# A change to a kernel

A Trainium2 kernel in raw Bass. Each change is traced through the code before it is run; then its result is given, and at the end why.

## The inputs

From the reference program:

~~~python
D_MODEL = 1024
BATCH = 1
SEQ = 256
DEPTH = 1
SSM_HEADS = 16
SSM_HEAD_DIM = 64
SSM_WIDTH = SSM_HEADS * SSM_HEAD_DIM
SSM_GROUPS = 2
SSM_STATE = 128
CONV_WIDTH = 4
CHUNK = 128
CONV_DIM = SSM_WIDTH + 2 * SSM_GROUPS * SSM_STATE
ATT_HEADS = 16
ATT_HEAD_DIM = 64
ATT_WIDTH = ATT_HEADS * ATT_HEAD_DIM
Q_BLOCK = 128
MIX_WIDTH = SSM_WIDTH + ATT_WIDTH
D_FF = 4 * D_MODEL
SPLITS = [SSM_WIDTH,
          SSM_WIDTH + CONV_DIM,
          SSM_WIDTH + CONV_DIM + SSM_HEADS,
          SSM_WIDTH + CONV_DIM + SSM_HEADS + ATT_WIDTH,
          SSM_WIDTH + CONV_DIM + SSM_HEADS + 2 * ATT_WIDTH,
          SSM_WIDTH + CONV_DIM + SSM_HEADS + 3 * ATT_WIDTH]
IN_COLS = SPLITS[-1] + ATT_HEADS
DEEPNORM_ALPHA = (2.0 * DEPTH) ** 0.25
DEEPNORM_BETA = (8.0 * DEPTH) ** -0.25
LN_EPS = 1e-5
RMS_EPS = 1e-5
DEPTH_2 = 2
N_MIXERS = 4
N_MEM = 256
EPS = 1e-6
NEG = -1e30
D_FF_2 = ((8 * D_MODEL // 3 + 255) // 256) * 256
POOL_WINDOWS = (2, 4, 8, 16)
NSA_HEADS = 16
def setup_inputs(seed=0):
    out = dict(first_inputs(seed))
    for name, value in second_inputs(seed + 1).items():
        if name != "x":
            out[name + "_2"] = value
    return out
def setup_inputs(seed=0):
    import zlib
    import numpy as np
    out = dict(_drawn_inputs(seed))
    spreads = {}
    factors = {'b_ada': 3.237,
     'conv_b': 8.0,
     'ssm_norm_w': 3.103,
     'attn_norm_w': 3.121,
     'ln1_b': 5.349,
     'ln2_b': 5.633,
     'ffn1_norm_2': 5.324,
     'mix_norm_2': 3.997,
     'xattn_norm_2': 8.0,
     'mem_norm_2': 8.0,
     'ffn2_norm_2': 6.377,
     'pool_b_2': 3.204,
     'nsa_cmp_pos_2': 2.68,
     'final_norm_2': 2.804}
    for name, (base, spread) in spreads.items():
        noise = np.random.default_rng([zlib.crc32(name.encode()), seed]).standard_normal(out[name].shape)
        drawn = base * np.exp(spread * noise) if base else spread * noise
        out[name] = __import__('jax').numpy.asarray(drawn.astype(out[name].dtype))
    for name, factor in factors.items():
        out[name] = (out[name] * factor).astype(out[name].dtype)
    return out
~~~

## The kernel

This version passes the check below. Parts that the changes do not touch are left out, as marked.

~~~python
from contextlib import ExitStack
import concourse.bass as bass
from concourse import mybir
F32 = mybir.dt.float32
F32R = mybir.dt.float32r
ACT = mybir.ActivationFunctionType
ALU = mybir.AluOpType
AX = mybir.AxisListType
P = 128
S = 256
D = 1024
KC = D // P
H = 16
HD = 64
# ... lines 15 to 20 stand in the diff
RING = 4
SLOT = 2048
AHEAD = 2
NEG = -1e30
ALPHA = 2.0 ** 0.25
EPS1, EPS2 = 1e-5, 1e-6
_WIDTHS = [("b_ada", 48), ("conv_w", 48), ("conv_b", 12), ("ssm_w", 8), ("attn_w", 8),
           ("ln1_g", 8), ("ln1_b", 8), ("ln2_g", 8), ("ln2_b", 8), ("ffn1", 16), ("mix", 16),
           ("xattn", 16), ("mem", 16), ("ffn2", 16), ("pool_b", 8), ("pool_s", 8), ("final", 8),
           ("pos_k", 16), ("pos_v", 16), ("w2k", 256), ("w2v", 128)]
COL, NPAR = {}, 0
# ... lines 32 to 37 left out
STAGES = ([("adaA", 8, SLOT, False), ("z", 4, SLOT, True), ("xbc", 6, SLOT, True), ("dtf", 1, 256, True),
           ("adaB", 16, SLOT, False), ("q", 4, SLOT, True), ("k", 4, SLOT, True), ("v", 4, SLOT, True),
           ("wout", 8, SLOT, True), ("ffin", 16, SLOT, True), ("ffout", 16, SLOT, True)]
          + _FFN(0, 1) + [("pool", 1, SLOT, True)] + _XATTN(0) + _FFN(0, 2)
          + _FFN(1, 1) + [("nq", 4, SLOT, True), ("nkc", 1, SLOT, True), ("nvc", 1, SLOT, True),
                          ("nks", 1, SLOT, True), ("nkw", 1, SLOT, True), ("nvs", 1, SLOT, True),
# ... lines 44 to 50 stand in the diff
            {"hi": 8, "lo": 8, "sq": 8, "acc": 8, "mean": 1, "root": 1}),
    "ffn": ([("ffin", 16), ("f1in0", 22), ("f2in0", 22), ("f1in1", 22), ("f2in1", 22)],
            {k: None for k in ("sg", "h", "hi", "lo")}),
    "mix": ([("ssmt", 1), ("foxt", 1), ("xa0t", 1), ("nsat", 1), ("xa1t", 1)],
            {"y": 1, "tr": 4, "tev": 4, "hi": 8, "lo": 8}),
# ... lines 56 to 71 left out
        self.n0, self.m0, self.j0 = n0, m0, j0
# ... lines 73 to 83 left out
def build(nc, w, xT_d, memT_d, par_d, rows_d, cond_d, out_d):
# ... lines 85 to 88 left out
    with ctx:
        def sb(name, shape, dt=F32, stack=ctx):
            return stack.enter_context(nc.sbuf_tensor(name, shape, dt))
# ... lines 92 to 97 left out
        X = sb("X", [P, KC, S])
# ... lines 99 to 103 left out
        ident = sb("ident", [P, P])
        U = sb("U", [P, P])
        SG = sb("SG", [P, S])
        mask = sb("mask", [P, S])
# ... lines 108 to 119 left out
        icnt = sb("icnt", [P, 4, 16])
        pool_bs = sb("pool_bs", [P, KC])
        nmax = sb("nmax", [P, 96])
        ssum = sb("ssum", [P, 96])
        mtmp = sb("mtmp", [P, 2, S])
# ... lines 125 to 131 stand in the diff
        lf = sb("lf", [P, 2, H])
        a_t = sb("a_t", [P, 2, H])
        negA = sb("negA", [P, H])
        dend = sb("dend", [P, H])
        dout = sb("dout", [P, H])
        rtok = sb("rtok", [P, 2])
        rtoks = sb("rtoks", [P, 2])
        rs = sb("rs", [P, 8])
        def place(name, shape, dt, kib):
            with ExitStack() as a:
                if kib:
                    sb(f"pad_{name}", [P, int(kib * 256)], F32, a)
                return sb(name, shape, dt, a)
        gu = [place(f"gu{b}", [P, 2, S], F32, 2 * b) for b in range(2)]
        sg = [place(f"sg{b}", [P, 2 * S], F32, 4 + 2 * b) for b in range(2)]
        hb = [place(f"hb{b}", [P, 2 * S], F32, 8 + 2 * b) for b in range(2)]
        Lm = [place(f"Lm{b}", [P, S], F32, b) for b in range(2)]
        Pr = [place(f"Pr{b}", [P, S], F32, 2 + b) for b in range(2)]
        PT = [place(f"PT{b}", [P, 2, P], F32, 4 + b) for b in range(2)]
        RB = [place(f"RB{b}", [P, 384], F32, 6 + 1.5 * b) for b in range(2)]
        Ot = place("Ot", [P, 512], F32, 9)
# ... lines 153 to 159 stand in the diff
        T8 = place("T8", [P, KC, S], F32, 64)
        AO = place("AO", [P, 2, D], F32, 72)
        CX = place("CX", [P, 12, S + 4], F32, 0)
        Zs = place("Zs", [P, 2, D], F32, 16)
        XsT = place("XsT", [P, 2, D], F32, 24)
        XB = place("XB", [P, 12, S], F32, 32)
        STt = place("STt", [P, 2, 512], F32, 44)
        xc = place("xc", [P, 2, D], F32, 48)
        Y = place("Y", [P, 2, D], F32, 56)
        BT = place("BT", [P, 2, P], F32, 72)
        xce = place("xce", [P, D], F32, 68)
        cond = place("cond", [P, D], F32, 74)
        qT = place("qT", [P, KC, S], F32, 16)
        kT = place("kT", [P, KC, S], F32, 24)
        V = place("V", [P, 2, D], F32, 48)
        ksd = place("ksd", [P, G_KV, S], F32, 24)
        kwd = place("kwd", [P, G_KV, S], F32, 28)
        vs = place("vs", [P, 2, 256], F32, 48)
        vw = place("vw", [P, 2, 256], F32, 50)
        Z = place("Z", [P, G_KV, S], F32, 52)
# ... lines 180 to 185 stand in the diff
        def pb(name):
            return ctx.enter_context(nc.psum_tensor(name, [P, 512], F32))
        G = [pb(f"G{b}") for b in range(2)]
        L = [pb(f"L{b}") for b in range(2)]
        T = [pb(f"T{b}") for b in range(2)]
        O = [pb(f"O{b}") for b in range(2)]
        sems = {}
        def q(name):
            key = SHARED[name][0] if name in SHARED else name.replace(".", "_")
            if key not in sems:
                sems[key] = sem(key)
            return sems[key]
        def nth(name, count):
            return (SHARED[name][1] if name in SHARED else 0) + count
# ... lines 200 to 209 left out
        def bc(ap, shape):
            return ap.broadcast_to(shape)
# ... lines 212 to 217 left out
                self.eng.wait_ge(self.sem, self.n)
        def taken(eng, j, i=0, groups=4):
            eng.wait_ge(s_ev[j % 2], j // 2 + 1 + i * (groups // 2))
        def all_taken(eng, j):
            for back in (1, 2):
# ... lines 223 to 228 stand in the diff
            sp.dma_start(cond[:], cond_d).then_inc(q("cond_in"), 16)
            sp.dma_start(memN[:], memT_d).then_inc(q("mem_in"), 16)
            users = [(s.split, (s.m0 if s.split else s.n0 - s.m0) + k) for s in order for k in range(s.slots)]
            def load(s, slot, i=0):
# ... lines 233 to 240 left out
            for s in order:
# ... lines 242 to 249 left out
                for slot in rest:
                    load(s, slot)
                    if s.n0 == 0 and slot == 1:
                        sp.dma_start(par[:], par_d).then_inc(s_par, 16)
                        sp.dma_start(rows[:], rows_d).then_inc(s_par, 16)
                        sp.dma_start(X[:], xT_d).then_inc(s_in, 16)
# ... lines 256 to 260 left out
        def _(pe):
            mm = nc.tensor.matmul
# ... lines 263 to 270 left out
            def gemm_a(s, slot, j, x_h, x_l, kn=KC, nf=2, k0=0, start=True, stop=True, cols=S,
                       ready=None, i=0, groups=4):
# ... lines 273 to 276 left out
                for f in range(nf):
                    for k in range(kn):
                        if ready and f == 0:
                            pe.wait_ge(q(ready), nth(ready, k + 1))
# ... lines 281 to 284 left out
            def gemm_b(s, slot, j, x_h, x_l, width=256, ready=None, k0=0):
# ... lines 286 to 289 left out
                for t in range(2):
                    for k in range(KC):
                        if ready and t == 0:
                            pe.wait_ge(q(ready), nth(ready, k + 1))
# ... lines 294 to 320 left out
            def attention(name, heads, hd, keys, qk, pv):
                units = [(h, t) for h in range(heads) for t in range(2)]
                per = 512 // hd
                for step in range(len(units) + 2):
                    if step < len(units):
                        h, t = units[step]
                        if step >= 2:
                            pe.wait_ge(q(name + ".l"), nth(name + ".l", step - 1))
                        qk(h, t, L[step % 2]).then_inc(q(name + ".qk"), 1)
                    if 1 <= step <= len(units):
                        u = step - 1
                        h, t = units[u]
                        nk = keys(t)
                        pe.wait_ge(q(name + ".p"), nth(name + ".p", u + 1))
                        if u >= 2:
                            pe.wait_ge(q(name + ".pt"), nth(name + ".pt", u - 1))
                        for c in range((nk + P - 1) // P):
                            w_ = min(P, nk - c * P)
                            last = nc.tensor.transpose(T[u % 2][0:w_, c * P:(c + 1) * P],
                                                       Pr[u % 2][:, c * P:c * P + w_], ident[:])
                        last.then_inc(q(name + ".tp"), 1)
                    if step >= 2:
                        u = step - 2
                        h, t = units[u]
                        nk = keys(t)
                        pe.wait_ge(q(name + ".pt"), nth(name + ".pt", u + 1))
                        half = h // per
                        if half and h % per == 0:
                            pe.wait_ge(q(name + ".o"), nth(name + ".o", 2 * (half - 1) + t + 1))
                        nch = (nk + P - 1) // P
                        for c in range(nch):
                            w_ = min(P, nk - c * P)
                            last = mm(O[t][:, (h % per) * hd:(h % per + 1) * hd], PT[u % 2][0:w_, c, :],
                                      pv(h, c), start=c == 0, stop=c == nch - 1)
                        last.then_inc(q(name + ".pv"), 1)
# ... lines 356 to 365 left out
            mm(L[1][:, H:2 * H], U[:], a_t[:, 1, :], start=True, stop=True).then_inc(q("ssm.cs"), 1)
# ... lines 367 to 385 left out
            for g in range(2):
                pe.wait_ge(q("ssm.xt"), 3 + g)
                mm(T[g][:, :], BT[:, g, :], xce[:, g * 512:(g + 1) * 512], start=True, stop=True).then_inc(q("ssm.state"), 1)
            for g in range(2):
                pe.wait_ge(q("ssm.st"), g + 1)
                mm(L[g][:, :], XB[:, 10 + g, P:2 * P], STt[:, g, :], start=True, stop=True).then_inc(q("ssm.off"), 1)
# ... lines 392 to 418 left out
            def qk_fox(h, t, bank):
                half = slice((h % 2) * HD, (h % 2 + 1) * HD)
                if t == 0:
                    pe.wait_ge(q("fox.rb"), h + 1)
# ... lines 423 to 450 left out
            def ffn_out(s, hidden, chunks, per_slot):
                kn = chunks // 2
                def tile_of(g, i=0, first=False):
                    for part in range(2):
                        if first:
                            pe.wait_ge(q(hidden), nth(hidden, (part + 1) * kn // per_slot))
# ... lines 457 to 471 left out
            def xattn(l, before):
                name = f"xa{l}"
                j = {x: st[f"x{x}{l}"].j0 for x in "kvqo"}
                for slot in range(4):
                    gemm_a(st[f"xk{l}"], slot, j["k"] + slot, hid_hi, hid_lo, k0=8,
                           ready=f"mem{l}.lo" if slot == 0 else None)
                for slot in range(4):
                    gemm_b(st[f"xv{l}"], slot, j["v"] + slot, hid_hi, hid_lo, k0=8)
                for slot in range(4):
                    gemm_a(st[f"xq{l}"], slot, j["q"] + slot, x_hi, x_lo,
                           ready=before + ".lo" if slot == 0 else None)
# ... lines 483 to 485 left out
                def qk(h, t, bank):
# ... lines 487 to 492 left out
                for slot in range(4):
                    gemm_a(st[f"xo{l}"], slot, j["o"] + slot, hid_hi, hid_lo,
                           ready=name + "t.lo" if slot == 0 else None)
# ... lines 496 to 499 left out
            for g in range(4):
# ... lines 501 to 505 left out
                for f in range(2):
                    for k in range(2):
                        last = mm3(G[j % 2][:, f * S:(f + 1) * S], wh[:, g, k, f, :], wl[:, g, k, f, :],
                                   x_hi[:, 2 * g + k, :], x_lo[:, 2 * g + k, :], k == 0, k == 1)
                last.then_inc(q("pmix.mm") if g < 3 else s_mm, 1)
# ... lines 511 to 513 left out
            for slot in range(4):
                gemm_a(st["nq"], slot, st["nq"].j0 + slot, x_hi, x_lo,
                       ready="f1out1.lo" if slot == 0 else None)
                if slot == 0:
                    mean("f1out1", L[0], by_token=True)
# ... lines 519 to 522 left out
            for b, name in enumerate(("cmpk", "cmpv")):
                pe.wait_ge(q("nsa.bk"), b + 1)
                for slot in range(2):
                    gemm_a(st[name], slot, st[name].j0 + slot, bk_hi[b], bk_lo[b], kn=16, nf=1, cols=60)
            w2k = par[:, COL["w2k"]:COL["w2k"] + 256].rearrange("p (k c) -> p k c", k=2)
# ... lines 528 to 551 stand in the diff
            attention("nw", H, HD, lambda t: P * (t + 1), qk_nsa(lambda hf, g, t: kwd[hf, g, 0:P * (t + 1)]),
                      lambda h, c: vw[:, c, (h // 4) * HD:(h // 4 + 1) * HD])
            transposes("nsat", AO)
            for slot in range(4):
                gemm_a(st["no"], slot, st["no"].j0 + slot, hid_hi, hid_lo,
                       ready="nsat.lo" if slot == 0 else None)
            xattn(1, "no")
            ffn(1, 2, "xo1")
            mean("f2out1", L[0])
        @block.scalar
        def _(act):
            act_ = nc.scalar.activation
            own = Chain(act, "act_own")
            at = [0]
            def split(s, slot, i=0):
                n = s.n0 + slot
                act.wait_ge(s_load[n % RING], 16 * (n // RING + 1) + 16 * i)
                act_(w_hi[n % RING][:, 0:s.size], raw[n % RING][:, 0:s.size], ACT.Copy).then_inc(s_hi, 1)
# ... lines 570 to 575 left out
            def root(name, bank, eps, event=".mean", count=1, out=Rs[:]):
                act.wait_ge(q(name + event), nth(name + event, count))
                act_(out, bank, ACT.Sqrt, bias=eps[:]).then_inc(q(name + ".root"), 1)
            def copies(s, outs, func=ACT.Copy, scale=1.0):
                for slot in range(s.slots):
                    splits_to(s.m0 + slot + AHEAD)
                    result(s, slot)
                    act_(outs(slot), tiles2(G[(s.j0 + slot) % 2]), func, scale=scale).then_inc(s_ev[(s.j0 + slot) % 2], 1)
            def row_squares(name, src, junk):
                act.wait_ge(q(name + ".in"), nth(name + ".in", 1))
                for t in range(2):
                    act_(junk, src[:, t, :], ACT.Square, accum_out=rtok[:, t:t + 1]).then_inc(q(name + ".ss"), 1)
                    act.wait_ge(q(name + ".ss"), nth(name + ".ss", t + 1))
                act_(rtoks[:], rtok[:], ACT.Sqrt, bias=eps1[:], scale=1.0 / D).then_inc(q(name + ".root"), 1)
# ... lines 590 to 596 left out
            def attention(name, heads, keys, base):
                for u in range(2 * heads):
                    h, t = divmod(u, 2)
                    act.wait_ge(q(name + ".l"), nth(name + ".l", u + 1))
                    if u >= 2:
                        act.wait_ge(q(name + ".tp"), nth(name + ".tp", u - 1))
                    nk, col = keys(t), base + t * heads + h
                    act_(Pr[u % 2][:, 0:nk], Lm[u % 2][:, 0:nk], ACT.Exp, bias=nmax[:, col:col + 1], scale=-1.0,
                         accum_out=ssum[:, col:col + 1]).then_inc(q(name + ".p"), 1)
            def hi_and_squares(name, ft, gain, squares=True):
                if gain:
                    act_(x_hi[:, ft, :], X[:, ft, :], ACT.Copy, scale=pc(*gain(ft))).then_inc(q(name + ".hi"), 1)
                if squares:
                    act_(T8[:, ft, :], X[:, ft, :], ACT.Square).then_inc(q(name + ".sq"), 1)
# ... lines 611 to 617 left out
            def ffn_in(s, before, width, chunks):
                def slot_(slot, i=0):
                    j = s.j0 + slot
                    if chunks == 2:
                        result(s, slot, i)
                        act_(sg[slot % 2][:, :], G[j % 2][:, :], ACT.Relu).then_inc(s_ev[j % 2], 1)
                    else:
                        taken(act, j, i)
                        act_(sg[slot % 2][:, 0:S], gu[slot % 2][:, 0, :], ACT.Silu).then_inc(q(s.name + ".sg"), 1)
                    act.wait_ge(q(s.name + ".h"), nth(s.name + ".h", slot + 1 + i * RING))
                    c0 = chunks * slot + i * (chunks * RING)
                    act_(hid_hi[:, bass.ds(c0, chunks), :], hb[slot % 2][:, 0:width].rearrange("p (k c) -> p k c", k=chunks),
                         ACT.Copy).then_inc(q(s.name + ".hi"), 1)
# ... lines 631 to 645 left out
            act_(cond[:], cond[:], ACT.Silu).then_inc(q("cact"), 1)
            act.wait_ge(q("mem_in"), 16)
            act_(T8[:], memN[:], ACT.Square).then_inc(q("mem.sq"), 1)
# ... lines 649 to 652 left out
            for ft in range(KC):
                act.wait_ge(q("h0.t"), ft + 1)
                act_(x_hi[:, ft, :], T8[:, ft, :], ACT.Copy).then_inc(q("h0.hi"), 1)
            copies(st["z"], lambda k: Zs[:, :, k * 256:(k + 1) * 256], ACT.Silu)
            s = st["xbc"]
            def conv_silu(ft):
                act.wait_ge(q("ssm.cv"), ft + 1)
                act_(XB[:, ft, :], XB[:, ft, :], ACT.Silu).then_inc(q("ssm.conv"), 1)
# ... lines 661 to 673 left out
            act_(tok["e"][:], tok["mag"][:], ACT.Exp, scale=-1.0).then_inc(q("ssm.exp"), 1)
            act_(negA[:], rows[:, 32:48], ACT.Exp).then_inc(q("ssm.exp"), 1)
            act.wait_ge(q("ssm.cs"), 1)
            act_(dend[:], L[1][:, 0:H], ACT.Exp).then_inc(q("ssm.ex"), 1)
            act_(dout[:], L[1][:, H:2 * H], ACT.Exp).then_inc(q("ssm.ex"), 1)
            for b in range(4):
                t, fh = divmod(b, 2)
                act.wait_ge(q("ssm.xtr"), b + 1)
                act_(XsT[:, t, fh * 512:(fh + 1) * 512], T[b % 2][:, :], ACT.Copy).then_inc(q("ssm.xt"), 1)
            act.wait_ge(q("ssm.bt"), 1)
            act_(BT[:], L[0][:, 0:S].rearrange("p (g c) -> p g c", g=2), ACT.Copy).then_inc(q("ssm.bts"), 1)
            for g in range(2):
                act.wait_ge(q("ssm.state"), g + 1)
                act_(STt[:, g, :], T[g][:, :], ACT.Copy).then_inc(q("ssm.st"), 1)
            for u in range(8):
# ... lines 689 to 691 left out
                act_(E[u % 2][:], T[u % 2][:, :].rearrange("p (k c) -> p k c", k=4), ACT.Exp).then_inc(q("ssm.e"), 1)
# ... lines 693 to 701 left out
            def layer_norm(name, s, lng, lnb, after, per):
                act_(X[:], X[:], ACT.Copy, scale=ALPHA).then_inc(q(name + ".ax"), 1)
# ... lines 704 to 706 left out
                act_(T8[:], X[:], ACT.Square).then_inc(q(name + ".sq8"), 1)
# ... lines 708 to 714 left out
            def after1(ft):
                act.wait_ge(q("ln1.t"), ft + 1)
                act_(x_hi[:, ft, :], T8[:, ft, :], ACT.Copy).then_inc(q("ln1.hi"), 1)
# ... lines 718 to 738 left out
            for g in range(4):
                act.wait_ge(q("pmix.p"), g + 1)
                src = (wa, wb)[g % 2]
                act_(x_hi[:, 2 * g:2 * g + 2, :], src[:, 2 * g:2 * g + 2, :], ACT.Copy).then_inc(q("pmix.hi"), 1)
# ... lines 743 to 749 left out
            root("f1out1", L[0][:, 0:S], eps2)
            root("f1out1", T[0][:, 0:2], eps2, count=2, out=RTs[:])
            for slot in range(1, 4):
                splits_to(st["nq"].m0 + slot + AHEAD)
            for b, name in enumerate(("nkc", "nvc")):
                splits_to(st[name].m0 + AHEAD)
                act.wait_ge(q("nsa.blk"), b + 1)
                act_(bk_hi[b][:], bk[:].rearrange("p j g n -> p j (g n)"), ACT.Copy).then_inc(q("nsa.bkh"), 1)
            splits_to(st["nks"].m0 + AHEAD)
            splits_to(st["nkw"].m0 + AHEAD)
            for name, out in (("nvs", vs), ("nvw", vw)):
# ... lines 761 to 763 left out
                if name == "nvs":
                    act.wait_ge(q("nsa.rt"), 1)
                for t in range(2):
                    last = act_(out[:, t, :], G[s.j0 % 2][:, t * 256:(t + 1) * 256], ACT.Copy, scale=RT[:, t:t + 1])
# ... lines 768 to 771 left out
            for t in range(2):
                last = act_(gates[:, t, :], G[s.j0 % 2][:, t * 48:(t + 1) * 48], ACT.Sigmoid, scale=RT[:, t:t + 1])
            last.then_inc(s_ev[s.j0 % 2], 1)
            for b, name in enumerate(("cmpk", "cmpv")):
                s = st[name]
# ... lines 777 to 789 stand in the diff
            residual("no", st["no"], lambda ft: ("xattn", 8 + ft), 2, 1)
            xattn(1, "no")
            ffn_in(st["f2in1"], "xo1", 256, 1)
            residual("f2out1", st["f2out1"], None, 1, 2)
            root("f2out1", L[0][:, 0:S], eps2)
        @block.vector
        def _(dve):
# ... lines 797 to 799 left out
            def split(s, slot, i=0):
                b = (s.n0 + slot) % RING
                dve.wait_ge(s_hi, s.m0 + slot + 1 + i * RING)
                v.tensor_tensor(w_lo[b][:, 0:s.size], raw[b][:, 0:s.size], w_hi[b][:, 0:s.size].bitcast(F32),
                                ALU.subtract).then_inc(s_lo, 1)
# ... lines 805 to 813 left out
            def inverse(name):
                dve.wait_ge(q(name + ".root"), nth(name + ".root", 1))
                own(v.reciprocal(R[:], Rs[:]))
# ... lines 817 to 822 left out
            def features_lo(name, chunk0, gain=None):
                for b in range(4):
                    dve.wait_ge(q(name + ".hi"), nth(name + ".hi", 2 * b + 2))
                    for f in range(2):
                        ft = 2 * b + f
                        v.scalar_tensor_tensor(hid_lo[:, chunk0 + ft, :], T[b % 2][:, f * S:(f + 1) * S],
                                               pc(gain, ft) if gain else 1.0, hid_hi[:, chunk0 + ft, :].bitcast(F32),
                                               ALU.mult, ALU.subtract).then_inc(q(name + ".lo"), 1)
                    dve.wait_ge(q(name + ".lo"), nth(name + ".lo", 2 * b + 2))
                    dve.nop().then_inc(q(name + ".tev"), 1)
            def attention(name, heads, hd, keys, masks, base, take):
                units = [(h, t) for h in range(heads) for t in range(2)]
                per = 512 // hd
                for step in range(len(units) + 2):
                    if step < len(units):
                        h, t = units[step]
                        nk, col = keys(t), base + t * heads + h
                        dve.wait_ge(q(name + ".qk"), nth(name + ".qk", step + 1))
                        if step >= 2:
                            dve.wait_ge(q(name + ".p"), nth(name + ".p", step - 1))
                        v.tensor_tensor_reduce(out=Lm[step % 2][:, 0:nk], in0=L[step % 2][:, 0:nk], in1=masks(t),
                                               scale=-1.0, scalar=3e38, op0=ALU.add, op1=ALU.min,
                                               accum_out=nmax[:, col:col + 1]).then_inc(q(name + ".l"), 1)
                    if 1 <= step <= len(units):
                        u = step - 1
                        h, t = units[u]
                        nk = keys(t)
                        rows_, nch = min(nk, P), (nk + P - 1) // P
                        dve.wait_ge(q(name + ".tp"), nth(name + ".tp", u + 1))
                        if u >= 2:
                            dve.wait_ge(q(name + ".pv"), nth(name + ".pv", u - 1))
                        v.tensor_copy(PT[u % 2][0:rows_, 0:nch, :],
                                      T[u % 2][0:rows_, 0:nch * P].rearrange("p (c n) -> p c n", c=nch))\
                            .then_inc(q(name + ".pt"), 1)
                    if step >= 3 and (step - 1) % (2 * per) == 0:
                        half = (step - 1) // (2 * per) - 1
                        for t in range(2):
                            dve.wait_ge(q(name + ".pv"), nth(name + ".pv", 2 * per * (half + 1) - 1 + t))
                            cols = slice(base + t * heads + half * per, base + t * heads + (half + 1) * per)
                            own(v.reciprocal(rs[:, 0:per], ssum[:, cols]))
                            take(half, t)
                            dve.wait_ge(q(name + ".o"), nth(name + ".o", 2 * half + t + 1))
            def out_view(half, t):
                return AO[:, t, half * 512:(half + 1) * 512]
# ... lines 867 to 873 left out
            def residual(name, s, nf, per, factor, gain):
                def lo(ft):
                    dve.wait_ge(q(name + ".hi"), nth(name + ".hi", ft + 1))
                    v.scalar_tensor_tensor(x_lo[:, ft, :], X[:, ft, :], pc(*gain(ft)), x_hi[:, ft, :].bitcast(F32),
                                           ALU.mult, ALU.subtract).then_inc(q(name + ".lo"), 1)
                for g in range(KC // nf):
                    j = s.j0 + g
                    if s.name == "pool":
                        if g < 3:
                            dve.wait_ge(q("pmix.mm"), g + 1)
# ... lines 884 to 961 left out
            for ft in range(KC + 1):
                if ft < KC:
                    v.tensor_scalar(T8[:, ft, :], X[:, ft, :], mod1[:, 8 + ft:9 + ft], mod[:, ft:ft + 1],
                                    ALU.mult, ALU.add).then_inc(q("h0.t"), 1)
                if ft:
                    dve.wait_ge(q("h0.hi"), ft)
                    v.tensor_tensor(x_lo[:, ft - 1, :], T8[:, ft - 1, :], x_hi[:, ft - 1, :].bitcast(F32),
                                    ALU.subtract).then_inc(q("h0.lo"), 1)
# ... lines 970 to 988 left out
            t32 = lambda c0: bc(rows[:, c0:c0 + 32].unsqueeze(1), [P, 2, 32])
            v.tensor_tensor(tok["v"][:], G[s.j0 % 2][:, 0:64].rearrange("p (t c) -> p t c", t=2), t32(0), ALU.add)\
# ... lines 991 to 994 left out
            own(v.tensor_scalar(tok["den"][:], tok["e"][:], 2.0, None, ALU.add))
            own(v.reciprocal(tok["y"][:], tok["den"][:]))
            own(v.tensor_tensor(tok["y"][:], tok["y"][:], tok["e"][:], ALU.mult))
            own(v.tensor_tensor(tok["y2"][:], tok["y"][:], tok["y"][:], ALU.mult))
            own(v.tensor_scalar(tok["poly"][:], tok["y2"][:], 2.0 / 17, 2.0 / 15, ALU.mult, ALU.add))
            for k in (13, 11, 9, 7, 5, 3, 1):
                own(v.tensor_tensor(tok["poly"][:], tok["poly"][:], tok["y2"][:], ALU.mult))
                own(v.tensor_scalar(tok["poly"][:], tok["poly"][:], 2.0 / k, None, ALU.add))
            own(v.tensor_tensor(tok["poly"][:], tok["poly"][:], tok["y"][:], ALU.mult))
            own(v.scalar_tensor_tensor(tok["sp"][:], tok["v"][:], 0.0, tok["poly"][:], ALU.max, ALU.add))
# ... lines 1005 to 1007 left out
            v.tensor_tensor(a_t[:], dt_t[:], bc(negA[:].unsqueeze(1), [P, 2, H]), ALU.mult).then_inc(q("ssm.a"), 1)
            ada_b = iter(range(st["adaB"].slots))
            def modulations(count):
                for _ in range(count):
# ... lines 1012 to 1018 stand in the diff
                own(v.tensor_tensor(h8(xc[:, t, fh * 512:(fh + 1) * 512]), h8(XsT[:, t, fh * 512:(fh + 1) * 512]),
                                    heads8(dt_t[:, t, 8 * fh:8 * fh + 8]), ALU.mult))
            dve.wait_ge(q("ssm.ex"), 2)
            v.tensor_tensor(xce[:].rearrange("p (h d) -> p h d", h=H), xc[:, 0, :].rearrange("p (h d) -> p h d", h=H),
                            bc(dend[:].unsqueeze(2), [P, H, HD]), ALU.mult).then_inc(q("ssm.xce"), 1)
            modulations(1)
            dve.wait_ge(q("ssm.cb"), 1)
            v.tensor_tensor(CB[:], O[0][:, :].rearrange("p (k c) -> p k c", k=4), bc(U[:].unsqueeze(1), [P, 4, P]),
                            ALU.mult).then_inc(q("ssm.cbm"), 1)
            dve.wait_ge(q("ssm.cbm"), 1)
            for u in range(9):
                if u < 8:
                    dve.wait_ge(q("ssm.e"), u + 1)
                    v.tensor_tensor(E[u % 2][:], E[u % 2][:], bc(CB[:, u // 2, :].unsqueeze(1), [P, 4, P]), ALU.mult)\
                        .then_inc(q("ssm.sc"), 1)
                    modulations(1)
                if u and u % 2 == 0:
                    c, g = divmod(u // 2 - 1, 2)
                    cols = slice(g * 512, (g + 1) * 512)
# ... lines 1038 to 1040 left out
                    v.tensor_tensor(Y[:, c, cols], O[g][:, :], Y[:, c, cols], ALU.add).then_inc(q("ssm.yo"), 1)
# ... lines 1042 to 1058 left out
            dve.wait_ge(q("fox.o"), nth("fox.o", 4))
# ... lines 1060 to 1062 left out
            def layer_norm(name, s, gate0, per):
                dve.wait_ge(q(name + ".ax"), nth(name + ".ax", 1))
                for g in range(KC):
# ... lines 1066 to 1068 left out
                    v.scalar_tensor_tensor(X[:, g, :], G[j % 2][:, 0:S], mod1[:, gate0 + g:gate0 + g + 1], X[:, g, :],
                                           ALU.mult, ALU.add).then_inc(s_ev[j % 2], 1)
# ... lines 1071 to 1075 left out
                v.tensor_tensor(X[:], X[:], bc(R[:].unsqueeze(1), [P, KC, S]), ALU.mult).then_inc(q(name + ".xn"), 1)
            layer_norm("wout", st["wout"], 16, 1)
            for ft in range(KC + 1):
                if ft < KC:
                    dve.wait_ge(q("wout.xf"), ft + 1)
                    v.tensor_scalar(T8[:, ft, :], X[:, ft, :], mod1[:, 32 + ft:33 + ft], mod[:, 24 + ft:25 + ft],
                                    ALU.mult, ALU.add).then_inc(q("ln1.t"), 1)
                if ft:
                    dve.wait_ge(q("ln1.hi"), nth("ln1.hi", ft))
                    v.tensor_tensor(x_lo[:, ft - 1, :], T8[:, ft - 1, :], x_hi[:, ft - 1, :].bitcast(F32),
                                    ALU.subtract).then_inc(q("ln1.lo"), 1)
            ffn_in(st["ffin"], None, 512, 2)
            layer_norm("ffout", st["ffout"], 40, 2)
            for ft in range(KC):
                dve.wait_ge(q("ln2.hi"), nth("ln2.hi", ft + 1))
                v.scalar_tensor_tensor(x_lo[:, ft, :], X[:, ft, :], pc("ffn1", ft), x_hi[:, ft, :].bitcast(F32),
                                       ALU.mult, ALU.subtract).then_inc(q("ln2.lo"), 1)
            def scaled_queries(s, scale, before):
                for slot in range(4):
# ... lines 1095 to 1099 left out
                    v.scalar_tensor_tensor(qT[:, 2 * slot:2 * slot + 2, :], tiles2(G[j % 2]), scale,
                                           bc(R[:].unsqueeze(1), [P, 2, S]), ALU.mult, ALU.mult).then_inc(s_ev[j % 2], 1)
# ... lines 1102 to 1125 left out
            for g, dst in enumerate((wa, wb, wa, wb)):
# ... lines 1127 to 1129 left out
                v.scalar_tensor_tensor(dst[:, c, 16:S], dst[:, c, 16:S], 1.0 / (2 << g), T8[:, c, 16:S],
                                       ALU.mult, ALU.subtract).then_inc(q("pmix.p"), 1)
# ... lines 1132 to 1147 left out
            v.reciprocal(RT[:], RTs[:]).then_inc(q("nsa.rt"), 1)
            def both_halves(s, dst, shift):
                result(s, 0)
                src = tiles2(G[s.j0 % 2])
                for half in range(2):
                    for to in range(2):
                        d_ = shift * to
                        a_, b_ = slice(half * 64, half * 64 + 64), slice(to * 64, to * 64 + 64)
                        last = v.tensor_tensor(dst[b_, half:G_KV:2, 0:S - d_], src[a_, :, d_:S],
                                               bc(R[a_, d_:S].unsqueeze(1), [64, 2, S - d_]), ALU.mult)
                last.then_inc(s_ev[s.j0 % 2], 1)
            for b, name in enumerate(("nkc", "nvc")):
# ... lines 1160 to 1165 left out
                for hj in range(2):
                    last = v.tensor_tensor(bk[:, 8 * hj:8 * hj + 8], Zr[:, 0:16:2, :, hj:hj + NCMP],
                                           bc(par[:, pos + 8 * hj:pos + 8 * hj + 8].unsqueeze(2).unsqueeze(3),
                                              [P, 8, G_KV, NCMP]), ALU.add)
                last.then_inc(q("nsa.blk"), 1)
                dve.wait_ge(q("nsa.bkh"), b + 1)
                v.tensor_tensor(bk_lo[b][:], bk[:].rearrange("p j g n -> p j (g n)"), bk_hi[b][:].bitcast(F32),
                                ALU.subtract).then_inc(q("nsa.bk"), 1)
            for name, dst in (("nks", ksd), ("nkw", kwd)):
                splits_to(st[name].m0 + AHEAD)
                both_halves(st[name], dst, 0)
            for name in ("nvs", "nvw", "ng", "cmpk", "cmpv"):
                splits_over(st[name])
            def gated_take(name, branch):
# ... lines 1180 to 1196 stand in the diff
            features_lo("nsat", 0)
            residual("no", st["no"], 2, 1, 1.0, lambda ft: ("xattn", 8 + ft))
            xattn(1, "no")
            ffn_in(st["f2in1"], "xo1", 256, 1)
            residual("f2out1", st["f2out1"], 1, 2, 0.5, None)
            inverse("f2out1")
            for ft in range(KC):
                v.scalar_tensor_tensor(T8[:, ft, :], X[:, ft, :], pc("final", ft), R[:], ALU.mult, ALU.mult)\
                    .then_inc(q("final"), 1)
        @block.gpsimd
        def _(pool):
            g_ = nc.gpsimd
            own = Chain(pool, "pool_own")
            def select(out, pattern, cm, op, fill, base=0):
# ... lines 1211 to 1217 stand in the diff
            select(U[:], [[1, P]], -1, ALU.is_ge, 0.0)
            select(SG[:, P:2 * P], [[-1, P]], 1, ALU.is_gt, 0.0)
            select(mask[:, P:2 * P], [[-1, P]], 1, ALU.is_ge, NEG)
# ... lines 1221 to 1226 stand in the diff
            own(last)
            g_.nop().then_inc(q("consts"), 1)
            own(g_.memset(CX[:, :, 0:3], 0.0))
            g_.nop().then_inc(q("ssm.pad"), 1)
            pool.wait_ge(q("ssm.a"), 1)
            for u in range(8):
# ... lines 1233 to 1235 left out
                g_.tensor_tensor(AS[u % 2][:], bc(SG[:, P:2 * P].unsqueeze(1), [P, 4, P]),
                                 bc(a_t[:, c, 8 * g + 4 * hq:8 * g + 4 * hq + 4].unsqueeze(2), [P, 4, P]), ALU.mult)\
                    .then_inc(q("ssm.as"), 1)
                if u == 1:
                    pool.wait_ge(q("ssm.xt"), 4)
                    for t in range(2):
                        last = g_.tensor_tensor(Y[:, t, :].rearrange("p (h d) -> p h d", h=H),
                                                XsT[:, t, :].rearrange("p (h d) -> p h d", h=H),
                                                bc(rows[:, 48:64].unsqueeze(2), [P, H, HD]), ALU.mult)
                    last.then_inc(q("ssm.dx"), 1)
            pool.wait_ge(q("ssmt.y"), nth("ssmt.y", 1))
            for h in range(H):
                if h >= 2:
                    pool.wait_ge(q("fox.qk"), nth("fox.qk", 2 * h - 2))
                g_.tensor_scalar(RB[h % 2][:, 0:P], SG[:, P:2 * P], lf[:, 0, h:h + 1], None, ALU.mult)
                g_.tensor_scalar(RB[h % 2][:, P:3 * P], SG[:, :], lf[:, 1, h:h + 1], None, ALU.mult)\
                    .then_inc(q("fox.rb"), 1)
# ... lines 1253 to 1263 left out
            def mem(l):
                for ft in range(KC):
                    own(g_.tensor_scalar(mtmp[:, ft % 2, :], memN[:, ft, :], pc("mem", 8 * l + ft), None, ALU.mult))
                    own(g_.tensor_copy(hid_hi[:, 8 + ft, :], mtmp[:, ft % 2, :]))
                    g_.tensor_tensor(hid_lo[:, 8 + ft, :], mtmp[:, ft % 2, :], hid_hi[:, 8 + ft, :].bitcast(F32),
                                     ALU.subtract).then_inc(q(f"mem{l}.lo"), 1)
# ... lines 1270 to 1307 left out
def lay_out(x):
# ... lines 1309 to 1328 left out
    nsa = g("nsa_w_in_2")[0]
# ... lines 1330 to 1337 left out
    w2k = np.transpose(w2[0], (1, 0, 2))
# ... lines 1339 to 1371 left out
~~~

## The check

Each version is built for the chip and then run in the instruction-level simulator with its race detector on. The run must end, and the outputs must be finite and agree with the reference within bounds. A version can fail by a data race, a semaphore race, a deadlock, NaN or inf, wrong values, a read of memory that it has not written, or a refusal by the build. The simulator fills memory that was never written with NaN and refuses most reads of bytes that still belong to an earlier tile. The race detector takes semaphore waits and drains, with what follows from them, as order. Queue order serves between TensorE's matmuls and transposes, except in the row-tile case below; on another engine it does not order a compute instruction's write after an earlier compute instruction's read, whatever the distance. It also counts as data races, when nothing orders them, two engines on one PSUM bank and 32-partition quadrant, reads included; two matmuls from different row tiles of one tiling mode into one bank and quadrant; and two Pool instructions in which different Q7 cores both read or both write the same 16 partitions, the cores being counted from each operand's start partition. A wait on an engine's compute instruction covers its earlier compute instructions. Most reads of SBUF or PSUM bytes last written under another tensor's name are refused, padding included.

## Change 1, to the kernel above

~~~diff
--- before.py
+++ after.py
@@ -15,6 +15,7 @@
 XH = 4
 G_KV = 4
 NCMP = (S - 32) // 16 + 1
+HB = 8 * NCMP
 CMP_J = 16
 HID1 = 4 * D // P
 HID2 = 22
@@ -44,7 +45,7 @@
                           ("nvw", 1, SLOT, True), ("ng", 1, 384, True), ("cmpk", 2, SLOT, True),
                           ("cmpv", 2, SLOT, True), ("no", 4, SLOT, True)] + _XATTN(1) + _FFN(1, 2))
 _FAMILIES = {
-    "att": ([("fox", 32), ("xa0", 8), ("nc", 32), ("ns", 32), ("nw", 32), ("xa1", 8)],
+    "att": ([("fox", 32), ("xa0", 8), ("ns", 32), ("nw", 32), ("xa1", 8)],
             {k: None for k in ("qk", "l", "p", "tp", "pt", "pv")} | {"o": 4}),
     "res": ([("wout", 1), ("ln1", 1), ("ffout", 1), ("ln2", 1), ("f1out0", 1), ("pool", 1), ("xo0", 1),
              ("f2out0", 1), ("f1out1", 1), ("no", 1), ("xo1", 1), ("f2out1", 1)],
@@ -125,7 +126,8 @@
         vis = sb("vis", [P, 1])
         cmask = sb("cmask", [P, 2, NCMP])
         KC_T = sb("KC_T", [P, G_KV, NCMP])
-        VC = sb("VC", [NCMP, G_KV, HD])
+        own_rows = sb("own_rows", [P, 8])
+        wc = sb("wc", [P, 2, H])
         gates = sb("gates", [P, 2, 48])
         tok = {n: sb("tok_" + n, [P, 2, 32]) for n in ("v", "mag", "e", "den", "y", "y2", "poly", "sp")}
         dt_t = sb("dt_t", [P, 2, H])
@@ -153,7 +155,7 @@
         AS = [place(f"AS{b}", [P, 4, P], F32, 2 * b) for b in range(2)]
         E = [place(f"E{b}", [P, 4, P], F32, 4 + 2 * b) for b in range(2)]
         CB = place("CB", [P, 4, P], F32, 8)
-        HG = [place(f"HG{b}", [P, 2, 60], F32, 10 + 0.5 * b) for b in range(2)]
+        HG = place("HG", [P, 2, 60], F32, 10)
         work_space = sb("work_space", [P, 12 * 256])
         hid_hi = place("hid_hi", [P, 32, S], F32R, 0)
         hid_lo = place("hid_lo", [P, 32, S], F32R, 32)
@@ -180,6 +182,9 @@
         bk = place("bk", [P, CMP_J, G_KV, NCMP], F32, 56)
         bk_hi = [place(f"bk_hi{b}", [P, CMP_J, 60], F32R, 60 + 8 * b) for b in range(2)]
         bk_lo = [place(f"bk_lo{b}", [P, CMP_J, 60], F32R, 64 + 8 * b) for b in range(2)]
+        LC = place("LC", [P, 2, H * NCMP], F32, 52)
+        HX = place("HX", [P, 2, HB], F32, 54)
+        VB = place("VB", [P, 512], F32, 56)
         wa = place("wa", [P, KC, S], F32, 16)
         wb = place("wb", [P, KC, S], F32, 24)
         arena = sb("arena", [P, 80 * 256])
@@ -223,6 +228,8 @@
                 taken(eng, j - back)
         def tiles2(bank):
             return bank[:, :].rearrange("p (f c) -> p f c", f=2)
+        def h8(ap):
+            return ap.rearrange("p (h d) -> p h d", h=8)
         block = ctx.enter_context(nc.Block())
         @block.sync
         def _(sp):
@@ -528,24 +535,37 @@
             w2v = par[:, COL["w2v"]:COL["w2v"] + 128].rearrange("p (k c) -> p k c", k=2)
             all_taken(pe, st["cmpv"].j0)
             for k in range(2):
-                last = mm(T[0][:, 0:60], w2k[:, k, :], HG[0][:, k, :], start=k == 0, stop=k == 1)
+                last = mm(T[0][:, 0:60], w2k[:, k, :], HG[:, k, :], start=k == 0, stop=k == 1)
             last.then_inc(q("nsa.kc"), 1)
             all_taken(pe, st["no"].j0)
-            for g in range(G_KV):
-                for k in range(2):
-                    last = mm(T[1][0:NCMP, g * HD:(g + 1) * HD], HG[1][:, k, g * NCMP:(g + 1) * NCMP],
-                              w2v[:, k, :], start=k == 0, stop=k == 1)
+            for k in range(2):
+                last = mm(T[1][0:HB, 0:HD], HX[:, k, :], w2v[:, k, :], start=k == 0, stop=k == 1)
             last.then_inc(q("nsa.kc"), 1)
-            pe.wait_ge(q("nsa.ready"), 2)
+            pe.wait_ge(q("nsa.ready"), 1)
+            for t in range(2):
+                for h in range(H):
+                    half = slice((h % 2) * HD, (h % 2 + 1) * HD)
+                    mm((L, G)[t][h % 2][:, h // 2 * NCMP:(h // 2 + 1) * NCMP], qT[half, h // 2, t * P:(t + 1) * P],
+                       KC_T[half, h // 4, :], start=True, stop=True).then_inc(q("nc.qk"), 1)
+            pe.wait_ge(q("nsa.vc"), 1)
+            for t in range(2):
+                pe.wait_ge(q("nc.w"), t + 1)
+                for half in range(2):
+                    last = nc.tensor.transpose(T[t][0:HB, half * P:(half + 1) * P],
+                                               LC[:, t, half * HB:(half + 1) * HB], ident[:])
+                last.then_inc(q("nc.tp"), 1)
+            for t in range(2):
+                pe.wait_ge(q("nc.pt"), t + 1)
+                for half in range(2):
+                    mm((O, G)[t][half][:, :], PT[t][0:HB, half, :], VB[0:HB, :], start=True, stop=True)\
+                        .then_inc(q("nc.pv"), 1)
             def qk_nsa(keys_of):
                 def f(h, t, bank):
                     half = slice((h % 2) * HD, (h % 2 + 1) * HD)
                     k = keys_of(half, h // 4, t)
                     return mm(bank[:, 0:k.shape[-1]], qT[half, h // 2, t * P:(t + 1) * P], k, start=True, stop=True)
                 return f
-            attention("nc", H, HD, lambda t: NCMP, qk_nsa(lambda hf, g, t: KC_T[hf, g, :]),
-                      lambda h, c: VC[:, h // 4, :])
-            pe.wait_ge(q("nc.o"), nth("nc.o", 4))
+            pe.wait_ge(q("nc.o"), 4)
             attention("ns", H, HD, lambda t: P * (t + 1), qk_nsa(lambda hf, g, t: ksd[hf, g, 0:P * (t + 1)]),
                       lambda h, c: vs[:, c, (h // 4) * HD:(h // 4 + 1) * HD])
             pe.wait_ge(q("ns.o"), nth("ns.o", 4))
@@ -777,13 +797,24 @@
                 for slot in range(2):
                     splits_to(s.m0 + slot + AHEAD)
                     result(s, slot)
-                    act_(HG[b][:, slot, :], G[(s.j0 + slot) % 2][:, 0:60], ACT.Gelu_apprx_tanh)\
+                    hidden = G[(s.j0 + slot) % 2][:, 0:60]
+                    if b == 0:
+                        out = HG[:, slot, :]
+                    else:
+                        out = HX[:, slot, :].rearrange("p (g h n) -> p g h n", g=G_KV, h=2)
+                        hidden = bc(hidden.rearrange("p (g n) -> p g n", g=G_KV).unsqueeze(2), [P, G_KV, 2, NCMP])
+                    act_(out, hidden, ACT.Gelu_apprx_tanh)\
                         .then_inc(s_ev[(s.j0 + slot) % 2], 1)
             act.wait_ge(q("nsa.kc"), 1)
             act_(KC_T[:], T[0][:, 0:60].rearrange("p (g n) -> p g n", g=G_KV), ACT.Copy).then_inc(q("nsa.ready"), 1)
-            act.wait_ge(q("nsa.kc"), 2)
-            act_(VC[:], T[1][0:NCMP, 0:256].rearrange("p (g n) -> p g n", g=G_KV), ACT.Copy).then_inc(q("nsa.ready"), 1)
-            attention("nc", H, lambda t: NCMP, 0)
+            for t in range(2):
+                act.wait_ge(q("nc.l"), t + 1)
+                act_(LC[:, t, :], LC[:, t, :], ACT.Exp).then_inc(q("nc.p"), 1)
+            for t in range(2):
+                for half in range(2):
+                    act.wait_ge(q("nc.pv"), 2 * t + half + 1)
+                    act_(AO[:, t, :].rearrange("p (h two d) -> p two h d", two=2, d=HD)[:, half], h8((O, G)[t][half][:, :]),
+                         ACT.Copy).then_inc(q("nc.o"), 1)
             attention("ns", H, lambda t: P * (t + 1), 32)
             attention("nw", H, lambda t: P * (t + 1), 64)
             features_hi("nsat", 0)
@@ -1012,7 +1043,6 @@
                     modulation(st["adaB"], next(ada_b))
             modulations(3)
             heads8 = lambda ap: bc(ap.unsqueeze(2), [P, 8, HD])
-            h8 = lambda ap: ap.rearrange("p (h d) -> p h d", h=8)
             for b in range(4):
                 t, fh = divmod(b, 2)
                 dve.wait_ge(q("ssm.xt"), b + 1)
@@ -1180,17 +1210,40 @@
                 def take(half, t):
                     g_ = gates[:, t, 24 * half + branch:24 * half + 24:3]
                     own(v.tensor_tensor(rs[:], rs[:], g_, ALU.mult))
-                    if branch == 0 and t == 0:
-                        own(v.tensor_scalar(rs[:], rs[:], vis[:], None, ALU.mult))
                     o3 = h8(O[t][:, :])
-                    if branch == 0:
-                        v.tensor_tensor(h8(out_view(half, t)), o3, heads8(rs[:]), ALU.mult).then_inc(q(name + ".o"), 1)
-                    else:
-                        v.tensor_tensor(h8(Ot[:]), o3, heads8(rs[:]), ALU.mult).then_inc(q(name + ".o"), 1)
-                        dve.wait_ge(q(name + ".o"), nth(name + ".o", 2 * half + t + 1))
-                        own(v.tensor_tensor(out_view(half, t), out_view(half, t), Ot[:], ALU.add))
+                    v.tensor_tensor(h8(Ot[:]), o3, heads8(rs[:]), ALU.mult).then_inc(q(name + ".o"), 1)
+                    dve.wait_ge(q(name + ".o"), nth(name + ".o", 2 * half + t + 1))
+                    own(v.tensor_tensor(out_view(half, t), out_view(half, t), Ot[:], ALU.add))
                 return take
-            attention("nc", H, HD, lambda t: NCMP, lambda t: cmask[:, t, :], 0, gated_take("nc", 0))
+            dve.wait_ge(q("nsa.kc"), 2)
+            v.tensor_tensor(h8(VB[0:HB, :]), bc(T[1][0:HB, 0:HD].unsqueeze(1), [HB, 8, HD]),
+                            bc(own_rows[0:HB, :].unsqueeze(2), [HB, 8, HD]), ALU.mult)\
+                .then_inc(q("nsa.vc"), 1)
+            heads = lambda ap: ap.rearrange("p (h n) -> p h n", h=H)
+            each = lambda ap: bc(ap.unsqueeze(2), [P, H, NCMP])
+            for t in range(2):
+                dve.wait_ge(q("nc.qk"), H * (t + 1))
+                for odd in range(2):
+                    own(v.tensor_tensor(heads(LC[:, t, :])[:, 8 * odd:8 * odd + 8],
+                                        (L, G)[t][odd][:, 0:HB].rearrange("p (h n) -> p h n", h=8),
+                                        bc(cmask[:, t, :].unsqueeze(1), [P, 8, NCMP]), ALU.add))
+                own(v.tensor_reduce(out=wc[:, t, :], in_=heads(LC[:, t, :]), op=ALU.max, axis=AX.X))
+                v.tensor_tensor(heads(LC[:, t, :]), heads(LC[:, t, :]), each(wc[:, t, :]), ALU.subtract)\
+                    .then_inc(q("nc.l"), 1)
+            for t in range(2):
+                dve.wait_ge(q("nc.p"), t + 1)
+                own(v.tensor_reduce(out=wc[:, t, :], in_=heads(LC[:, t, :]), op=ALU.add, axis=AX.X))
+                own(v.reciprocal(wc[:, t, :], wc[:, t, :]))
+                own(v.tensor_tensor(wc[:, t, :].rearrange("p (two h) -> p two h", two=2),
+                                    wc[:, t, :].rearrange("p (two h) -> p two h", two=2),
+                                    gates[:, t, :].rearrange("p (h two b) -> p b two h", two=2, b=3)[:, 0], ALU.mult))
+                if t == 0:
+                    own(v.tensor_scalar(wc[:, t, :], wc[:, t, :], vis[:], None, ALU.mult))
+                v.tensor_tensor(heads(LC[:, t, :]), heads(LC[:, t, :]), each(wc[:, t, :]), ALU.mult).then_inc(q("nc.w"), 1)
+            for t in range(2):
+                dve.wait_ge(q("nc.tp"), t + 1)
+                v.tensor_copy(PT[t][0:HB, :, :], T[t][0:HB, 0:2 * P].rearrange("p (c n) -> p c n", c=2)).then_inc(q("nc.pt"), 1)
+            dve.wait_ge(q("nc.o"), 4)
             attention("ns", H, HD, lambda t: P * (t + 1), causal, 32, gated_take("ns", 1))
             attention("nw", H, HD, lambda t: P * (t + 1), causal, 64, gated_take("nw", 2))
             dve.nop().then_inc(q("nsat.y"), 1)
@@ -1211,7 +1264,7 @@
                 own(g_.affine_select(out=out, in_=out, compare_op=op, fill=fill, base=base, pattern=pattern,
                                      channel_multiplier=cm))
             for t_, x_ in ((ones_d, 1.0 / D), (ones, 1.0), (zero, 0.0), (eps1, EPS1), (eps2, EPS2), (ident, 0.0),
-                           (U, 1.0), (SG, 1.0), (mask, 0.0), (vis, 1.0), (cmask, 0.0)):
+                           (U, 1.0), (SG, 1.0), (mask, 0.0), (vis, 1.0), (own_rows, 1.0), (cmask, 0.0)):
                 last = g_.memset(t_[:], x_)
             own(last)
             select(ident[:], [[-1, P]], 1, ALU.not_equal, 1.0)
@@ -1221,6 +1274,8 @@
             select(vis[:], [[0, 1]], 1, ALU.is_ge, 0.0, base=-31)
             for t in range(2):
                 select(cmask[:, t, :], [[-16, NCMP]], 1, ALU.is_ge, NEG, base=P * t - 31)
+            select(own_rows[:], [[-NCMP, 8]], 1, ALU.is_ge, 0.0)
+            select(own_rows[:], [[NCMP, 8]], -1, ALU.is_ge, 0.0, base=NCMP - 1)
             own(g_.iota(icnt[:, 3, :], [[1, 16]], base=1, channel_multiplier=0, allow_small_or_imprecise_dtypes=True))
             for g in range(4):
                 last = g_.tensor_scalar(icnt[:, g, :], icnt[:, 3, :], float(2 << g), None, ALU.min)
~~~

### Trace

1. The hunks, in order.
- `HB = 8 * NCMP`; NCMP = 224 // 16 + 1 = 15, so HB = 120.
- "nc" leaves the "att" family; `nc.*` names get semaphores of their own.
- `VC` goes; `own_rows` [128, 8] and `wc` [128, 2, 16] are new.
- `HG` becomes one tile at 10 KiB.
- New placed tiles: `LC` [128, 2, 240] at 52 KiB, `HX` [128, 2, 120] at 54, `VB` [128, 512] at 56.
- `h8` moves to the outer scope.
- PE: T[1] value matmul; 32 score matmuls into L and G; 4 transposes into T; 4 matmuls into O and G; `nsa.ready` 1, `nsa.vc`, `nc.qk/w/tp/pt/pv/o`.
- ACT: Gelu into `HX` with a broadcast input; Exp on `LC`; copies into `AO`.
- DVE: builds `VB`, does the softmax on `LC`, copies into `PT`, waits on `nc.o` 4.
- Pool: memset and two selects on `own_rows`.

2. Do the placements overlap? `LC` is 480 × 4 = 1920 bytes, 52 to 53.875 KiB. `HX` is 960 bytes, 54 to 54.94. `VB` is 56 to 58. They are disjoint from one another, from `vw` (50 to 52) and from `bk_hi[0]` (60). They reuse `Z` (52 to 56) and `bk` (56 to 59.75). `HX` is written after ACT's `act.wait_ge(q("nsa.blk"), 2)`, which follows DVE's last `Zr` read. `VB` is written after `nsa.kc` 2; PE reached that after `nsa.bk` 2, the last reader of `bk`. Each new tile is written whole under its own name in the rows later read.

3. `own_rows`: the first select keeps p − 15j ≥ 0, the second keeps 14 − p + 15j ≥ 0. Column j is 1 on partitions 15j to 15j + 14; j = 7 gives 105 to 119. Both come before `consts`, each wrapped in `own`.

4. Head order. `HX` columns run (g, h, n), so row block j of T[1] holds group j // 2. `LC` holds parity `odd` in heads 8·odd to 8·odd + 7, slot j being head 2j + odd, whose group is (2j + odd) // 4 = j // 2. For j = 0, 3, 7 the groups are 0, 1, 3 on both sides. The gates view "(h two b)" gives column 6j + 3·two, which is 3 × head. The `AO` view "(h two d)" puts slot j of `half` at head 2j + half. The indices agree.

5. Finite values? A token below 31 has all 15 scores masked: score + NEG rounds to −1e30, the max is −1e30, the difference 0, Exp 1, sum 15; `vis` then zeroes the weight. No NaN arises.

6. Score matmuls and row tiles. Even heads use partitions 0 to 63, odd heads 64 to 127. h = 0 writes L[0] columns 0:15, h = 1 L[1] 0:15, h = 15 L[1] 105:120; t = 1 does likewise in G[0], G[1]. Every bank receives one row tile only among these. Each matmul has start and stop set, and the Trainium skill, PSUM — Partial Sum Buffer, says that such a start clears bits and leaves data, so earlier columns survive. G is free through `all_taken(pe, st["no"].j0)`, which covers both Gelu reads. L[0] was last read by `root("f1out1", L[0]...)`, covered by ACT's later `nsa.ready`.

7. DVE against PE on those banks. DVE reads L at `nc.qk` 16 while PE writes G: different banks. It reads G at 32. `nc.qk` has a single incrementing engine, with matmuls completing in order.

8. T banks. T[0] was read by ACT's `KC_T` copy, closed by `nsa.ready` 1. T[1] was read by the `VB` product, closed by `pe.wait_ge(q("nsa.vc"), 1)`. Transposes take [128, 120] into [120, 128] fp32. DVE copies T[0] after `nc.tp` 1 while PE may write T[1]. The "ns" transposes follow `nc.o` 4, which follows `nc.pv` and `nc.pt` 2.

9. Output matmuls. t = 0 writes O[0], O[1]; t = 1 writes G[0], G[1], 512 columns each, K = 120. G's DVE readers precede `nc.l` 2 and so `nc.pt` 2. ACT reads bank n at `nc.pv` n + 1 while PE writes later, different banks. The "no" gemms reuse G long after `pe.wait_ge(q("nc.o"), 4)`.

10. In-place `LC` and `wc`. Can DVE's second loop overwrite `wc[:, t, :]` before the subtract read it? `nc.p` t + 1 follows ACT's wait on `nc.l` t + 1, which is that subtract. The final multiply reads `wc` after `own`. `LC` writes by DVE follow `nc.p` plus the `own` on the reduce. At `nc.p` 1 DVE touches t = 0 while ACT works on t = 1, disjoint bytes.

11. `gates` is written by ACT before the Exp, so `nc.p` covers it. `PT[t]` was last read by xa0's matmuls, long since waited on. The DVE operands each hold at most one PSUM input, all starting at partition 0.

12. `AO` (72 to 80 KiB) is now written by ACT. It overlaps `bk_lo[1]` (72 to 75.75), read by the cmpv gemms; `nc.pv` comes from later PE instructions. `bk_hi[1]` ends at 71.75. DVE's "ns" adds into `AO` follow `dve.wait_ge(q("nc.o"), 4)`. All 1024 columns are written for both t.

13. Waits removed with the three `attention("nc", ...)` calls. The family offsets shrink evenly, provided they are derived from `_FAMILIES`; lines 56 to 71 are left out. `pe.wait_ge(q("nsa.ready"), 2)` becomes 1, with one increment left. In "ns" steps 0 and 1, `Lm` and `Pr` reuse relies on xa0's finished chain, and L's DVE readers are covered through `nc.o`. `HG` is read after `all_taken(pe, st["cmpv"].j0)`.

14. Semaphores: eight names leave sharing or are new (`nc.qk, l, p, w, tp, pt, pv, o`) plus `nsa.vc`, nine in all. The Trainium skill, Trainium Kernel Development and Optimization, gives 256 per core; the existing total cannot be formed from the printed lines. The kernel's use of sharing suggests that the budget matters.

15. Deadlock? PE waits `nsa.vc` after DVE's first new instruction, which needs only `nsa.kc` 2. The chain qk → l → p → w → tp → pt → pv → o runs forward for both t, and DVE issues both `nc.l` before waiting on `nc.p`. No cycle appears.

16. The Gelu input is a zero-step broadcast from PSUM with three free dims, [4, 2, 15]; partitions come from dim 0 only. On broadcast reads by ScalarE the Trainium skill does not say; 120 elements go in and 120 out.

17. Weighing. No printed line gives a fault. The open risks are the semaphore count and the ScalarE broadcast, both build matters. The riskiest new access is the write of G by the t = 1 output matmuls after DVE's reads, closed by `pe.wait_ge(q("nc.pt"), t + 1)`. The version is expected to pass.

Verdict before the run: it passes the check (chance of passing: 75 in 100).

### Result

The version passed the check.

## Why change 1 passed

A near version failed with a data race:

~~~text
PsumBankConflict: PSUM bank conflict (core 0): PE WRITE(L0) and the earlier PE WRITE(L0) both use PSUM bank 2, partitions 0-31, and nothing orders them: the earlier instruction is PE instruction #9717 and engine PE is only synchronized with PE instructions through #9712. PSUM collision: two Tensor Engine matmuls from different row tiles (stationary operands at SBUF partitions 0 and 64, tiling mode 64x128) write the same PSUM bank quadrant (partitions 0-127 and 0-127) without ordering. The PE array runs different row tiles of one tiling mode concurrently; on trn2 this is NRT error 1004 (PSUM_COLLISION) at 4 or more fp32 columns per matmul and silently wrong sums at 1-2 columns.
[cut]
~~~

From that version to this one (the hunks that bear on the fault; 8 others are left out):

~~~diff
--- before.py
+++ after.py
@@ -546,7 +546,6 @@
                 for h in range(H):
                     half = slice((h % 2) * HD, (h % 2 + 1) * HD)
-                    last = mm(L[t][:, h * NCMP:(h + 1) * NCMP], qT[half, h // 2, t * P:(t + 1) * P],
-                              KC_T[half, h // 4, :], start=True, stop=True)
-                last.then_inc(q("nc.qk"), 1)
+                    mm((L, G)[t][h % 2][:, h // 2 * NCMP:(h // 2 + 1) * NCMP], qT[half, h // 2, t * P:(t + 1) * P],
+                       KC_T[half, h // 4, :], start=True, stop=True).then_inc(q("nc.qk"), 1)
             pe.wait_ge(q("nsa.vc"), 1)
             for t in range(2):
@@ -1044,5 +1044,4 @@
             modulations(3)
             heads8 = lambda ap: bc(ap.unsqueeze(2), [P, 8, HD])
-            h8 = lambda ap: ap.rearrange("p (h d) -> p h d", h=8)
             for b in range(4):
                 t, fh = divmod(b, 2)
~~~

The weakest place is the loop of score matmuls. `half = slice((h % 2) * HD, (h % 2 + 1) * HD)` takes `qT[half, ...]` from partition 0 for even heads and 64 for odd heads, so consecutive matmuls come from different row tiles. The near version sent all 16 heads of one t into one bank, `L[t][:, h * NCMP:(h + 1) * NCMP]`, with no wait between them. Its message names two PE writes of L0 in bank 2, #9717 being the earlier, with stationary operands at partitions 0 and 64 in tiling mode 64x128; the pair is likely an even head and the odd head after it at t = 0.

The rule comes from the message, and the Trainium skill, PSUM — Partial Sum Buffer, agrees: different row tiles of one tiling mode may not write one bank and quadrant unordered, and disjoint columns do not help.

The passing line is `(L, G)[t][h % 2]`: L[0] and G[0] receive the 8 even heads, L[1] and G[1] the 8 odd heads, 8 × 15 = 120 columns each, so every bank sees one row tile. DVE waits for `nc.qk` at `H * (t + 1)`, 16 and 32, and reads each bank by `odd`. In `attention`, `L[step % 2]` does change row tile from one head to the next, but only after the `.l` wait. No chip run is shown: not run.

The trace in hindsight. Step 6 decided it: it placed even and odd heads on partitions 0 and 64, followed h = 0, 1 and 15 to their banks and columns, and found one row tile per bank. Step 17 named the t = 1 write of G as the riskiest access, while the near run failed at the score matmuls of step 6. Steps 2, 6, 11 and 13 rested partly on left-out lines: the `Zr` view, the bodies of `result` and `own`, and the `SHARED` offsets. The result settles the two open doubts for the build and the simulator: the nine added semaphores fit, and the ScalarE broadcast read is accepted; on the chip it is not run.

To carry over. When a change issues back-to-back 64-row matmuls whose operands alternate between start partitions 0 and 64, list the PSUM bank that each one writes. Check that no bank and quadrant receives both row tiles in one tiling mode without a semaphore wait that covers the earlier matmul, or an explicit drain, between them, even at disjoint columns.
